# A change to a kernel

A Trainium2 kernel in Tile. Each change is traced through the code before it is run; then its result is given, and at the end why.

## The inputs

From the reference program:

~~~python
D_MODEL = 1024
BATCH = 1
SEQ = 256
DEPTH = 2
CTX_LEN = 256
GRID_W = 64
N_MIXERS = 2
FFN_DIM = 2816
N_FOURIER_GROUPS = 4
FOURIER_GROUP_DIM = D_MODEL // N_FOURIER_GROUPS
RET_HEADS = 4
RET_QK_DIM = D_MODEL // RET_HEADS
RET_V_DIM = 2 * D_MODEL // RET_HEADS
RET_QK_TOTAL = RET_HEADS * RET_QK_DIM
RET_V_TOTAL = RET_HEADS * RET_V_DIM
RET_IN_DIM = 2 * RET_QK_TOTAL + 2 * RET_V_TOTAL
RET_CHUNK = 128
ROPE_BASE = 10000.0
N_MOD = 9
NORM_EPS = 1e-6
N_FOURIER_LAYERS = (DEPTH + N_MIXERS - 1) // N_MIXERS
N_RET_LAYERS = DEPTH // N_MIXERS
D_FF = 2816
HG_DK = 128
HG_HEADS = D_MODEL // HG_DK
HG_DV = D_MODEL // HG_HEADS
HG_WK = HG_HEADS * HG_DK
HG_WV = HG_HEADS * HG_DV
HG_CHUNK = 64
ATT_PATTERNS = ((128, 1), (512, 4), (2048, 16))
ATT_GROUPS = 3
ATT_HEADS = 4
ATT_DH = 128
ATT_W = ATT_GROUPS * ATT_HEADS * ATT_DH
ATT_OUT = ATT_HEADS * ATT_DH
ROPE_THETA = 10000.0
EPS = 1e-6
P_IN = sum(SPLIT_SIZES)
_drawn_inputs = setup_inputs
def setup_inputs(seed=0):
    out = dict(first_inputs(seed))
    for name, value in second_inputs(seed + 1).items():
        if name != "x":
            out[name + "_2"] = value
    return out
def setup_inputs(seed=0):
    import zlib
    import numpy as np
    out = dict(_drawn_inputs(seed))
    spreads = {}
    factors = {'ada_b': 2.926,
     'norm_g': 4.055,
     'four_b': 8.0,
     'hgrn_lb_logits_2': 3.436,
     'attn_q_norm_2': 8.0,
     'attn_k_norm_2': 8.0}
    for name, (base, spread) in spreads.items():
        noise = np.random.default_rng([zlib.crc32(name.encode()), seed]).standard_normal(out[name].shape)
        drawn = base * np.exp(spread * noise) if base else spread * noise
        out[name] = __import__('jax').numpy.asarray(drawn.astype(out[name].dtype))
    for name, factor in factors.items():
        out[name] = (out[name] * factor).astype(out[name].dtype)
    return out
~~~

## The kernel

This version passes the check below. Parts that the changes do not touch are left out, as marked.

~~~python
import numpy as np
from collections import deque
from contextlib import ExitStack
import concourse.bass as bass
import concourse.tile as tile
from concourse import mybir
from concourse._compat import with_exitstack
F32 = mybir.dt.float32
F32R = mybir.dt.float32r
I32 = mybir.dt.int32
U8 = mybir.dt.uint8
AF = mybir.ActivationFunctionType
OP = mybir.AluOpType
# ... lines 14 to 16 left out
KT = 8
N1 = 512
N2 = 256
# ... lines 20 to 22 left out
NRAW = 4
NSLOT = 44
# ... lines 25 to 34 left out
def const_tables():
# ... lines 36 to 59 left out
    ss = np.concatenate([-s, s], axis=1).astype(f)
    t["arope"] = np.stack([cc, ss], axis=0).reshape(2, 2, 128, 128).transpose(2, 0, 1, 3).copy()
# ... lines 62 to 70 left out
    for h in (1, 2, 4, 8, 16):
        hm.append((p // (2 * h) == q // (2 * h)) & (p % (2 * h) < h) & (q % (2 * h) >= h))
    t["hmask"] = np.stack(hm).transpose(1, 0, 2).astype(f)
    return t
class Ker:
    def __init__(self, tc, I, out, plan):
        self.tc, self.nc, self.I, self.out = tc, tc.nc, I, out
        self.V, self.A, self.T = self.nc.vector, self.nc.scalar, self.nc.tensor
        self.free = deque(range(NSLOT))
        self.where = {}
# ... lines 81 to 94 stand in the diff
    def pools(self, ctx):
        tc = self.tc
        self.cst = ctx.enter_context(tc.tile_pool(name="cst", bufs=1))
        self.raw = ctx.enter_context(tc.tile_pool(name="raw", bufs=NRAW))
        self.wsp = ctx.enter_context(tc.tile_pool(name="wsp", bufs=3))
        self.tmpp = ctx.enter_context(tc.tile_pool(name="tmpp", bufs=4))
        self.ar = ctx.enter_context(tc.tile_pool(name="ar", bufs=1))
        self.stp = ctx.enter_context(tc.tile_pool(name="stp", bufs=2))
        self.psp = ctx.enter_context(tc.tile_pool(name="psp", bufs=NMM, space=PSUM))
        self.pax = ctx.enter_context(tc.tile_pool(name="pax", bufs=8 - NMM, space=PSUM))
    def alloc(self, shape, dt=F32):
        i = self.free.popleft()
        self.uid += 1
        t = self.ar.tile(shape, dt, name=f"s{i}_{self.uid}", tag=f"s{i}")
        self.where[id(t)] = (i, t)
        self.peak = max(self.peak, NSLOT - len(self.free))
        return t
    def rel(self, *ts):
        for t in ts:
            i, _ = self.where.pop(id(t))
            self.free.append(i)
    def tmp(self, shape, dt=F32):
        return self.tmpp.tile(shape, dt, name="tmp", tag="tmp")
    def mm(self, shape=(128, 512)):
        return self.psp.tile(list(shape), F32, name="mm", tag="mm")
    def aux(self, shape=(128, 512)):
        return self.pax.tile(list(shape), F32, name="aux", tag="aux")
# ... lines 122 to 127 stand in the diff
        self.rawt[i] = (t, v, n)
    def _split(self, i):
        src, raw = self.plan[i]
        if raw:
            return
        t, v, n = self.rawt.pop(i)
# ... lines 134 to 148 stand in the diff
                if self.wsplit >= (self.wget if self.hold is None else self.hold) + 3:
                    break
                self._split(self.nspl)
                self.wsplit += 1
            self.nspl += 1
    def resume(self):
        self.splim = None
        if self.plan is not None:
            self.flush()
            self.pump()
    def get(self, src, raw=False):
        self.asked.append((src, raw))
        i = self.nget
        self.nget += 1
        if self.plan is None:
            return (self.nc, self.nc) if not raw else self.nc
# ... lines 165 to 179 stand in the diff
                f()
        elif self.bg:
            if not self.quiet:
# ... lines 183 to 188 stand in the diff
        self.quiet = False
    def defer(self, fn):
        self.pend.append(fn)
    def flush(self):
        while self.pend:
            self.pend.popleft()()
    def mm3(self, ps, ah, al, bh, bl, first, last):
        T = self.T
        T.matmul(ps, ah, bh, start=first, stop=False)
        T.matmul(ps, ah, bl, start=False, stop=False)
        T.matmul(ps, al, bh, start=False, stop=last)
    def split_to(self, h, l, src):
        self.A.activation(h, src, AF.Copy)
        self.V.tensor_sub(l, src, h.bitcast(F32))
    def rsqrt(self, ms, n):
        V = self.V
        t = self.tmpp.tile([128, 3, n], F32, name="nw", tag="nw", bufs=3)
        h, y, a = t[:, 0], t[:, 1], t[:, 2]
        V.tensor_scalar(h, ms, EPS, -0.5, OP.add, OP.mult)
        V.tensor_scalar(y.bitcast(I32), h.bitcast(I32), -0.5, float(0x5f3759df - 2 ** 30 - 2 ** 22), OP.mult,
                        OP.add)
        for _ in range(3):
            V.tensor_mul(a, y, y)
            V.tensor_mul(a, a, h)
            V.scalar_tensor_tensor(y, a, 1.5, y, OP.add, OP.mult)
        return y
class Split:
    def __init__(self, K, nt, n):
        self.K, self.n, self.per = K, n, 512 // n
        self.hs, self.ls = [], []
        self.grow(nt)
    def grow(self, nt):
        K, n = self.K, self.n
        cnt = -(-nt // self.per)
        self.hs += [K.alloc([128, self.per, n], F32R) for _ in range(cnt)]
        self.ls += [K.alloc([128, self.per, n], F32R) for _ in range(cnt)]
    def h(self, k, a=0, b=None):
        return self.hs[k // self.per][:, k % self.per, a:b or self.n]
    def l(self, k, a=0, b=None):
        return self.ls[k // self.per][:, k % self.per, a:b or self.n]
    def rel(self):
        self.K.rel(*[t for t in self.hs + self.ls if t is not None])
    def rel_k(self, k):
        self.K.rel(self.hs[k], self.ls[k])
        self.hs[k] = self.ls[k] = None
class Many:
    def __init__(self, K, nt, n, dt=F32):
        self.K, self.n, self.per = K, n, 512 // n
        cnt = -(-nt // self.per)
        self.ts = [K.alloc([128, self.per, n], dt) for _ in range(cnt)]
    def __call__(self, k, a=0, b=None):
        return self.ts[k // self.per][:, k % self.per, a:b or self.n]
    def rel(self):
        self.K.rel(*self.ts)
# ... lines 243 to 252 left out
class Model(Ker):
    def consts(self):
        nc, V = self.nc, self.V
# ... lines 256 to 268 left out
        self.rb = self.cst.tile([128, N2], F32, name="rb")
# ... lines 270 to 280 left out
    def ada_first(self, ch):
        V, A, T = self.V, self.A, self.T
        w = self.I["ada_n"].rearrange("(k p) m -> p k m", p=128)
        pa = self.aux([128, 256])
        for k in range(0, KT, 2):
            r = self.get(w[:, k:k + 2, ch * D:(ch + 1) * D], raw=True)
# ... lines 287 to 292 left out
        A.activation(sb, pa, AF.Copy)
# ... lines 294 to 298 left out
        for s in range(2):
            src = pt.rearrange("p i (j q) -> p i j q", j=4)[:, :, :, s]
            V.tensor_tensor(m[:, :, :, s], src, bias, OP.add)
        self.ada_use(0, ch)
    def ada_use(self, l, ch):
        V = self.V
        g = ch // 3
        if ch % 3 == 1:
            ng = self.v("norm_g", 24 * l + 8 * g)
            for s in range(2):
                V.scalar_tensor_tensor(self.ca[:, 8 * g:8 * g + 8, s], self.mod[:, 8 * ch:8 * ch + 8, s],
                                       1.0, ng, OP.add, OP.mult)
# ... lines 311 to 313 left out
    def ada_begin(self):
        self.cb = []
        for n in ("c", "c_ctx"):
            t = [self.alloc([128, 512]) for _ in range(2)]
            src = self.I[n + "_row"]
            for i in range(2):
                self.nc.scalar.dma_start(t[i], bass.AP(tensor=src.tensor, offset=src.offset + 512 * i,
                                                       ap=[[0, 128], [1, 512]])
                                         if self.plan is not None else None)
            self.cb.append(t)
        self.bg.append(lambda: [self.A.activation(t, t, AF.Silu) for tt in self.cb for t in tt])
    def ada_steps(self, l, ch):
        V = self.V
        ns = 2 if (l == 0 or ch < 5) else 1
        st = {}
        def part(q, j):
            def f():
                if j == 0:
                    row = 9216 * l + 1024 * ch + 256 * q
                    src = self.I["ada_t"][row:row + 256].rearrange("(j p) k -> p j k", p=128)
                    st["r"] = self.get(src, raw=True)
                    if q == 0:
                        st["a"] = self.stp.tile([128, 8, 2, 2], F32, name="ada", tag="ada", bufs=2)
                r, a = st["r"], st["a"]
                for s in range(ns):
                    for i in range(2):
                        jk = self.tmpp.tile([128, 512], mybir.dt.bfloat16, name="jb", tag="jb", bufs=1)
                        V.scalar_tensor_tensor(jk, r[:, j, 512 * i:512 * i + 512], 1.0, self.cb[s][i],
                                               OP.mult, OP.mult, accum_out=a[:, 2 * q + j, s, i:i + 1])
                if q == 3 and j == 1:
                    for s in range(ns):
                        m = self.mod[:, 8 * ch:8 * ch + 8, s]
                        V.tensor_add(m, a[:, :, s, 0], a[:, :, s, 1])
                        V.tensor_add(m, m, self.v("ada_b", 72 * l + 8 * ch))
                    self.ada_use(l, ch)
            return f
        return [f for q in range(4) for f in (part(q, 0), part(q, 1)) + ((None,) if q % 2 else ())]
    def stat(self, d, c, sqs=None, scale=None, keep=False):
# ... lines 352 to 357 left out
        if scale is None:
            self.A.activation(q, src, AF.Square)
        else:
            self.A.activation(q, src, AF.Square, scale=scale)
# ... lines 362 to 378 left out
    def norm_steps(self, g, s, H, wait=0, gap=2, per=2, xa=None):
        V, A = self.V, self.A
# ... lines 381 to 384 left out
        def tiles(d0, d1):
            def f():
                if d0 == 0:
                    st["pb"] = self.aux([128, 256])
                    self.bcast(st["pb"], st["r"], 256)
                for d in range(d0, d1):
                    sc, b = self.ca[:, 8 * g + d, s:s + 1], self.mod[:, 24 * g + d, s:s + 1]
                    h, l = H.h(d, c.start, c.stop), H.l(d, c.start, c.stop)
                    if xa:
                        t = xa(d)
                        V.tensor_mul(t, t, st["pb"])
                        A.activation(h, t, AF.Identity, bias=b)
                        self.flush()
                        self.defer(lambda t=t, h=h, l=l, b=b: V.scalar_tensor_tensor(
                            l, t, b, h.bitcast(F32), OP.add, OP.subtract))
                        continue
                    t = self.tmp([128, 256])
                    V.tensor_mul(t, self.x[:, d, c], st["pb"])
                    A.activation(h, t, AF.Identity, scale=sc, bias=b)
                    f = self.tmp([128, 256])
                    V.tensor_scalar(f, t, sc, b, OP.mult, OP.add)
                    self.flush()
                    self.defer(lambda f=f, h=h, l=l: V.tensor_sub(l, f, h.bitcast(F32)))
                if d1 == KT:
                    self.flush()
                    if xa:
                        xa.rel()
            return f
        return [None] * wait + [one] + [None] * (gap - 1) + [tiles(d, d + per) for d in range(0, KT, per)]
    def gemm_t(self, ps, u, X, m, c, k0, k1, first, last, j0=0):
        wh, wl = u
        for k in range(k0, k1):
            e = slice(128 * m, 128 * m + 128)
            self.mm3(ps, wh[:, k - k0, e], wl[:, k - k0, e], X.h(k - j0, c.start, c.stop),
                     X.l(k - j0, c.start, c.stop), first and k == k0, last and k == k1 - 1)
    def gemm_n(self, ps, u, X, tt, k0=0, k1=KT):
        wh, wl = u
        for k in range(k0, k1):
            c0 = 128 * tt
            self.mm3(ps, X.h(k, c0, c0 + 128), X.l(k, c0, c0 + 128), wh[:, k - k0], wl[:, k - k0],
                     k == k0, k == k1 - 1)
    def ffn2s(self, H, wg, wu, wd, gate, g_next, mid=None, late=(1, 1, 4)):
        both = slice(0, N1)
        Gs = {}
        def up(f0, f1):
            G = Gs[f0] = Split(self, f1 - f0, N1)
            for f in range(f0, f1, 2):
                ug = self.getw(wg, 0, KT, 128 * f, 128 * f + 256)
                pg = [self.mm() for _ in range(2)]
                if f == 0:
                    self.hold = self.wget
                    uu = self.getw(wu, 0, KT, 128 * f, 128 * f + 256)
                    pu = [self.mm() for _ in range(2)]
                    for c in STREAM:
                        for u, p in ((ug, pg), (uu, pu)):
                            for m in range(2):
                                self.gemm_t(p[m][:, c], u, H, m, c, 0, KT, True, True)
                                self.tick()
                        self.drain_urgent()
                    self.hold = None
                    for m in range(2):
                        self.ffn_act(G, m, pg[m], pu[m], N1)
                    continue
                for m in range(2):
                    self.gemm_t(pg[m], ug, H, m, both, 0, KT, True, True)
                    self.tick()
                uu = self.getw(wu, 0, KT, 128 * f, 128 * f + 256)
                for m in range(2):
                    pu = self.mm()
                    self.gemm_t(pu, uu, H, m, both, 0, KT, True, True)
                    self.ffn_act(G, f - f0 + m, pg[m], pu, N1)
                    self.tick()
            self.flush()
        def down(f0, f1):
            G = Gs[f0]
            ks = ((f0, f0 + 5), (f0 + 5, f1)) if f1 - f0 > 8 else ((f0, f1),)
            for mp in range(4):
                pd = [self.mm() for _ in range(2)]
                for k0, k1 in ks:
                    u = self.getw(wd, k0, k1, 256 * mp, 256 * mp + 256)
                    for m in range(2):
                        self.gemm_t(pd[m], u, G, m, both, k0, k1, k0 == f0, k1 == f1, f0)
                        if k1 == f1:
                            self.resid(2 * mp + m, pd[m], gate, both)
                        self.tick()
            G.rel()
# ... lines 471 to 474 left out
        H.rel()
# ... lines 476 to 478 left out
        H = self.by_stream(Gs[18], 18, wd, gate, g_next, None, late)
        Gs[18].rel()
        return H
    def resid(self, d, ps, gate, c):
        for s in range(2):
            e = slice(max(c.start, STREAM[s].start), min(c.stop, STREAM[s].stop))
            if e.start < e.stop:
                self.V.scalar_tensor_tensor(self.x[:, d, e], ps[:, e.start - c.start:e.stop - c.start],
                                            gate(d, s), self.x[:, d, e], OP.mult, OP.add)
    def by_stream(self, G, f0, w, gate, g_next, evac=None, late=(1, 1, 4)):
        us = [self.getw(w, f0, f0 + 4, 0, 512)]
        self.hold = self.wget
        us.append(self.getw(w, f0, f0 + 4, 512, 1024))
        H = None
        self.quiet = True
        for s, c in enumerate(STREAM):
            xa = Many(self, KT, N2)
            for d in range(KT):
                ps = self.mm([128, 256])
                self.gemm_t(ps, us[d // 4], G, d % 4, c, f0, f0 + 4, True, True, f0)
                (evac or (lambda d, ps, c: self.resid(d, ps, gate, c)))(d, ps, c)
                self.stat(d, c)
                self.A.activation(xa(d), self.x[:, d, c], AF.Copy, scale=self.ca[:, 8 * g_next + d, s:s + 1])
                self.tick()
                if s == 1 and d == 3:
                    self.hold = None
            if s == 0:
                H = Split(self, KT, N1)
                self.urgent.extend(self.norm_steps(g_next, 0, H, 2, 2, xa=xa))
        self.drain_urgent()
        self.quiet = True
        self.urgent.extend(self.norm_steps(g_next, 1, H, *late, xa=xa))
        return H
    HALVES = ((0, 12), (12, 22))
    def ffn(self, X, wg, wu, wd, resid, after=None, shift=False):
        n = N2 + 2 if shift else N2
        cx, c = slice(0, n), slice(0, N2)
        for hi, (f0, f1) in enumerate(self.HALVES):
            G = Split(self, f1 - f0, N2)
            for f in range(f0, f1, 2):
                ug = self.getw(wg, 0, KT, 128 * f, 128 * f + 256)
                pg = [self.mm([128, n]) for _ in range(2)]
                for m in range(2):
                    self.gemm_t(pg[m], ug, X, m, cx, 0, KT, True, True)
                    self.tick()
                uu = self.getw(wu, 0, KT, 128 * f, 128 * f + 256)
                for m in range(2):
# ... lines 526 to 529 left out
                    self.ffn_act(G, f - f0 + m, pg[m], pu, N2, self.rb, shift)
                    self.tick()
# ... lines 532 to 535 left out
            for mp in range(4):
                pd = [self.mm([128, N2]) for _ in range(2)]
                if hi == 1 and mp == 3:
                    self.splim = self.nget + 3
                for k0, k1 in ((f0, km), (km, f1)):
                    u = self.getw(wd, k0, k1, 256 * mp, 256 * mp + 256)
                    for m in range(2):
                        self.gemm_t(pd[m], u, G, m, c, k0, k1, k0 == f0, k1 == f1, f0)
                        if k1 == f1:
                            resid(2 * mp + m, pd[m])
                            if after and hi == 1:
                                after(2 * mp + m)
                            self.tick()
            self.resume()
            G.rel()
    def ffn_act(self, G, f, pg, pu, n, rb=None, shift=False):
        V, A = self.V, self.A
        sg = self.tmp([128, n])
        g = self.tmp([128, n])
        if rb is None:
            A.activation(sg, pg, AF.Silu)
# ... lines 557 to 590 left out
    def fourier(self, H, g_next):
        V, A, T = self.V, self.A, self.T
        th, tl, sh, sl = self.dft
        Ys = [Split(self, 0, N2) for _ in range(2)]
        steps = [(g, s) for s in range(2) for g in range(4)]
        UV = {}
        def one(g, s):
            uh = [self.alloc([128, 512], F32R) for _ in range(2)]
            ul = [self.alloc([128, 512], F32R) for _ in range(2)]
            for tt in range(2):
                ps = self.mm()
                for dt in range(2):
                    k, c = 2 * g + dt, 256 * s + 128 * tt
                    self.mm3(ps, H.h(k, c, c + 128), H.l(k, c, c + 128), th[dt], tl[dt], dt == 0, dt == 1)
                self.split_to(uh[tt], ul[tt], ps)
                self.tick()
            UV[g, s] = (uh, ul)
            if s == 1:
                H.rel_k(2 * g)
                H.rel_k(2 * g + 1)
        def two(g, s):
            uh, ul = UV.pop((g, s))
            Y = Ys[s]
            Y.grow(2)
            for mt in range(2):
# ... lines 616 to 623 left out
                self.tick()
            self.rel(*uh, *ul)
        for i, (g, s) in enumerate(steps):
# ... lines 627 to 630 left out
            if i:
                two(*steps[i - 1])
        two(*steps[-1])
# ... lines 634 to 636 left out
        gate = lambda d, s: self.mod[:, 40 + d, s:s + 1]
        for i in range(2):
            u = self.getw(w, 0, 4, 512 * i, 512 * i + 512)
            for m in range(4):
# ... lines 641 to 643 left out
                self.resid(4 * i + m, ps, gate, slice(0, N1))
                self.tick()
        def evac(d, ps, c):
            s = c.start // 256
            t = self.tmp([128, 256])
            V.tensor_scalar(t, ps, self.v("four_b", d, 1), gate(d, s), OP.add, OP.mult)
# ... lines 650 to 653 left out
        H = self.by_stream(Shift, 4, w, None, g_next, evac)
        for Y in Ys:
            Y.rel()
        return H
    def ret_prep(self):
        nc, V = self.nc, self.V
        self.rr = [self.alloc([128, 2, 256]) for _ in range(2)]
# ... lines 661 to 666 left out
        nc.scalar.dma_start(t[:, 0], bass.AP(tensor=src.tensor, offset=src.offset, ap=[[0, 128], [1, 8]])
                            if self.plan is not None else None)
# ... lines 669 to 673 left out
    def ret_mask(self, hd):
        V, A = self.V, self.A
# ... lines 676 to 687 left out
        A.activation(mc, self.dist, AF.Exp, bias=nd256[:, f], scale=nd[:, f])
        t2 = self.tmp([128, 2, 256])
        A.activation(t2, self.dist, AF.Exp, bias=nd256[:, b], scale=pd[:, b])
# ... lines 691 to 693 left out
        V = self.V
# ... lines 695 to 701 left out
    def retention(self, H, before, after):
        V, A, T = self.V, self.A, self.T
        wi, wo = self.I["ret_w_in"][0], self.I["ret_w_out"][0]
        gate = lambda d, s: self.mod[:, 40 + d, s:s + 1]
        def out_proj(hd, O, last):
            for mp in range(2):
                u = self.getw(wo, 4 * hd, 4 * hd + 4, 512 * mp, 512 * mp + 512)
                for m in range(4):
                    ps = self.mm([128, 256])
                    self.gemm_t(ps, u, O, m, LAT, 0, 4, True, True)
                    self.resid(4 * mp + m, ps, gate, LAT)
                    if last:
                        after(4 * mp + m)
                    self.tick()
# ... lines 716 to 718 left out
        for hd in range(4):
            uq = self.getw(wi, 0, KT, 256 * hd, 256 * hd + 256)
            pq = [self.mm([128, 256]) for _ in range(2)]
            for m in range(2):
                self.gemm_t(pq[m], uq, H, m, LAT, 0, KT, True, True)
                self.tick()
# ... lines 725 to 729 left out
            yr, sg = [], []
            for q in range(2):
                c = 4096 + 512 * hd + 256 * q
                ug = self.getw(wi, 0, KT, c, c + 256)
                sg.append(self.alloc([128, 2, 256]))
                for m in range(2):
                    ps = self.mm([128, 256])
                    self.gemm_t(ps, ug, H, m, LAT, 0, KT, True, True)
                    A.activation(sg[q][:, m], ps, AF.Silu)
                    self.tick()
            self.drain_urgent()
            uk = self.getw(wi, 0, KT, 1024 + 256 * hd, 1280 + 256 * hd)
            pk = [self.mm() for _ in range(2)]
            for m in range(2):
                self.gemm_t(pk[m], uk, H, m, slice(0, N1), 0, KT, True, True)
                self.tick()
# ... lines 746 to 748 left out
            for m in range(2):
                A.activation(c32[:, m], pk[m][:, 256:], AF.Copy, scale=1.0 / 16)
            kh = [self.alloc([128, 2, 256], F32R) for _ in range(2)]
            kl = [self.alloc([128, 2, 256], F32R) for _ in range(2)]
# ... lines 753 to 755 left out
            def v_unit(q):
                c = 2048 + 512 * hd + 256 * q
                uv = self.getw(wi, 0, KT, c, c + 256)
                vh = [self.alloc([128, 2, 256], F32R) for _ in range(2)]
                vl = [self.alloc([128, 2, 256], F32R) for _ in range(2)]
                for tt in range(4):
                    ps = self.mm([128, 256])
                    self.gemm_n(ps, uv, H, tt)
                    self.split_to(vh[tt // 2][:, tt % 2], vl[tt // 2][:, tt % 2], ps)
                    self.tick()
                return vh, vl
            def y_unit(v):
                vh, vl = v
                y = self.alloc([128, 2, 256])
                for e in range(2):
# ... lines 771 to 776 left out
                    A.activation(y[:, e], ps, AF.Copy)
                yr.append(y)
                self.rel(*vh, *vl)
            v0 = v_unit(0)
            Ph = [self.alloc([128, 2, 256], F32R) for _ in range(2)]
            Pl = [self.alloc([128, 2, 256], F32R) for _ in range(2)]
# ... lines 783 to 799 left out
            if hd == 3:
                H.rel()
                before()
            self.rel(*Ph, *Pl)
            O = self.gnorm(yr, sg)
# ... lines 805 to 810 left out
    def gnorm(self, yr, sg):
        V, A, T = self.V, self.A, self.T
# ... lines 813 to 829 left out
        def s3():
            pb = self.aux([128, 256])
            self.bcast(pb, st["mu"], 256)
            sq = [self.tmp([128, 2, 256]) for _ in range(2)]
# ... lines 834 to 839 left out
            for i in range(2):
                V.tensor_mul(yr[i], yr[i], sg[i])
# ... lines 842 to 844 left out
        def s5():
# ... lines 846 to 851 left out
            self.rel(*yr, *sg)
        s1()
        self.urgent.extend([None, s2, None, s3, None, None, s4, s5])
        return O
    def shifted_begin(self, g):
        self.X = Split(self, KT, N2 + 2)
        self.Xg = lambda d: self.ca[:, 8 * g + d, 0:1]
        for d in range(KT):
            b = self.mod[:, 24 * g + d, 0:1].to_broadcast([128, 2])
            self.A.activation(self.X.h(d, N2), b, AF.Copy)
            self.V.tensor_sub(self.X.l(d, N2), b, self.X.h(d, N2).bitcast(F32))
    def final_begin(self):
        V = self.V
        self.X = Split(self, KT, N2)
# ... lines 866 to 868 left out
        self.sq2 = self.alloc([128, N2])
# ... lines 870 to 872 left out
    def final_end(self):
        self.flush()
        V = self.V
# ... lines 876 to 887 left out
        def two():
            pb = self.aux([128, N2])
            self.bcast(pb, self.rt, N2)
            self.A.activation(self.rb, pb, AF.Copy)
        def three():
            pb = self.aux([128, N2])
            self.bcast(pb, st["r1"], N2)
# ... lines 895 to 897 left out
        self.urgent.extend([one, None, two, three])
        return self.X
    def pre_begin(self, name, l):
        self.X = Split(self, KT, N2)
        self.Xg = lambda d: self.v(name, 8 * l + d, 1)
    def pre(self, d):
        x, g = self.x[:, d, LAT], self.Xg(d)
        h, l = self.X.h(d, 0, N2), self.X.l(d, 0, N2)
        self.A.activation(h, x, AF.Copy, scale=g)
        self.flush()
        self.defer(lambda: self.V.scalar_tensor_tensor(l, x, g, h.bitcast(F32), OP.mult, OP.subtract))
        self.stat(d, LAT, keep=True)
    def pre_end(self):
# ... lines 911 to 915 left out
        def two():
            pb = self.aux([128, N2])
            self.bcast(pb, self.rt, N2)
            self.A.activation(self.rb, pb, AF.Copy)
        self.urgent.extend([one, None, two])
        return self.X
    def b2_consts(self):
        nc, V, A = self.nc, self.V, self.A
# ... lines 924 to 929 left out
        t = [self.alloc([128, 3, 128]) for _ in range(2)]
# ... lines 931 to 947 left out
        V.tensor_sub(self.lb[:, 0], w[:, 1], w[:, 1])
        V.tensor_sub(self.lb[:, 1], w[:, 3], w[:, 1])
        self.onw = self.cst.tile([128, 2, 8], F32, name="onw")
        V.tensor_scalar(self.onw.rearrange("p l k -> p (l k)"), self.v("hgrn_out_norm_2", 0, 16), 0.5, None, OP.mult)
# ... lines 952 to 958 stand in the diff
        ps = self.mm([128, 2, 256])
        for m in range(2):
            self.gemm_t(ps[:, m], u, X, m, LAT, 0, KT, True, True)
            self.tick()
        return ps
    def unit_n(self, X, n, off):
        c = self.COLS[n] + off
        u = self.getw(self.w_in, 0, KT, c, c + 256)
        ps = self.mm([128, 2, 256])
        for tt in range(2):
            self.gemm_n(ps[:, tt], u, X, tt)
            self.tick()
        return ps
    def by_r(self, dst, ps):
        self.V.tensor_tensor(dst, ps, self.rb[:, None, :].to_broadcast([128, 2, 256]), OP.mult)
# ... lines 974 to 979 stand in the diff
        for i, n in enumerate(("attn_q_norm_2", "attn_k_norm_2")):
            src = self.I[n][l]
            self.nc.scalar.dma_start(gq[i].rearrange("p g d -> p (g d)"),
                                     bass.AP(tensor=src.tensor, offset=src.offset, ap=[[0, 128], [1, 384]])
# ... lines 984 to 1012 stand in the diff
            for h in range(2):
                ps = self.mm([128, 2, 256])
# ... lines 1015 to 1028 stand in the diff
                self.splim = self.nget + 2
            u = self.getw(I["w_out_2"][l], 0, KT, 256 * mp, 256 * mp + 256)
            for m in range(2):
                ps = self.mm([128, 256])
                self.gemm_t(ps, u, Mg, m, LAT, 0, KT, True, True)
                d = 2 * mp + m
                V.tensor_add(self.x[:, d, :N2], ps, self.x[:, d, :N2])
                self.pre(d)
        self.resume()
        Mg.rel()
        return self.pre_end()
    def hgrn_in(self, l, p, X):
        V, A = self.V, self.A
        L, S, k, q, v, gt = [self.alloc([128, 2, 256]) for _ in range(6)]
        def hf(ps):
# ... lines 1044 to 1046 left out
            def f():
                for m in range(2):
                    d = 2 * p + m
                    V.tensor_scalar(z[:, m], z[:, m], self.olb[:, l, d:d + 1], self.lb[:, l, d:d + 1], OP.mult,
                                    OP.add)
                V.tensor_scalar(k, z, -1.0, 1.0, OP.mult, OP.add)
# ... lines 1053 to 1064 stand in the diff
            self.drain_urgent()
            hf(pf)
            hq(pq)
        else:
            hf(self.unit_t(X, "hf", 256 * p))
            hq(self.unit_t(X, "hq", 256 * p))
        ps = self.unit_n(X, "hi", 256 * p)
        for tt in range(2):
            A.activation(v[:, tt], ps[:, tt], AF.Copy, scale=self.rth[:, tt:tt + 1])
        ps = self.unit_t(X, "hg", 256 * p)
# ... lines 1075 to 1082 stand in the diff
        st = {}
        def halves(t, h):
            w = t.rearrange("p a (n two h) -> p (a n) two h", two=2, h=h)
            return w[:, :, 0, :], w[:, :, 1, :]
        def prep(i):
# ... lines 1088 to 1090 left out
                st["k", i] = self.alloc([128, 2, 256])
            qt, kt = st["q", i % 2], st["k", i % 2]
            if i < 2:
                A.activation(qt, L, AF.Exp)
                A.activation(kt, S, AF.Exp)
# ... lines 1096 to 1103 stand in the diff
                sl, _ = halves(S, h)
                n = 256 // h
                V.tensor_add(sl, sl, hi[:, :, h - 1:h].to_broadcast([128, n, h]))
                V.tensor_add(hi, hi, lo[:, :, h - 1:h].to_broadcast([128, n, h]))
        def prod(i):
# ... lines 1109 to 1118 left out
        def merge(i):
            ps = st.pop(("p", i))
            if i < 0:
                self.rel(k)
                c = 256 + 128 * (p % 2)
                st["at"] = self.x[:, 0:6, c:c + 128].rearrange("p (a i) t -> p a i t", a=2)
            at = st["at"]
            dg = at[:, :, 0:3:2, :]
            if i < 0:
                for a in range(2):
                    V.tensor_tensor(dg[:, a], ps[:, a], self.hm0[:, None, :].to_broadcast([128, 2, 128]),
                                    OP.mult)
            elif LEV[i] <= 16:
                for a in range(2):
                    V.copy_predicated(dg[:, a], self.hm[:, i + 1, None, :].to_broadcast([128, 2, 128]), ps[:, a])
            elif LEV[i] < 128:
                h = LEV[i]
                for r in range(0, 128, 2 * h):
                    A.activation(dg[r:r + h, :, :, r + h:r + 2 * h], ps[r:r + h, :, :, r + h:r + 2 * h], AF.Copy)
            else:
                A.activation(at[:, :, 1, :], ps[:, :, 0, :], AF.Copy)
        def out1():
            at = st["at"]
            self.rel(L, S, q, *[st.pop((c, i)) for c in "qk" for i in range(2)])
# ... lines 1143 to 1148 left out
            A.activation(o, po, AF.Copy)
# ... lines 1150 to 1153 left out
        def out2():
# ... lines 1155 to 1158 left out
            V.tensor_mul(st["o"], st["o"], gt)
            self.rel(gt)
        def out3():
# ... lines 1162 to 1166 left out
            h, lo = self.oa.hs[p], self.oa.ls[p]
            for a in range(2):
                w = self.onw[:, l, 2 * p + a:2 * p + a + 1]
                A.activation(h[:, a], o[:, a], AF.Copy, scale=w)
                V.scalar_tensor_tensor(lo[:, a], o[:, a], w, h[:, a].bitcast(F32), OP.mult, OP.subtract)
            self.rel(o)
        steps = []
        for i in range(-1, 10):
            def step(i=i):
                if 0 <= i - 1 < 8 or i == 0:
# ... lines 1177 to 1183 stand in the diff
    def attn_in(self, l, p, X):
        V, A = self.V, self.A
        self.uid += 1
        ss = self.stp.tile([128, 2, 3, 2, 2], F32, name="ss", tag="ss")
        QR = {}
        for kind in range(2):
            for g in range(3):
                tb = self.alloc([128, 2, 2, 128])
                gg = self.gq[kind][:, g, None, :]
# ... lines 1193 to 1197 left out
                ps = self.unit_n(X, ("aq", "ak")[kind], 512 * g + 256 * p)
                p4 = ps.rearrange("p t (h d) -> p t h d", h=2)
                for tt in range(2):
                    for hd in range(2):
                        jk = self.tmpp.tile([128, 128], F32, name="jk", tag="jk", bufs=2)
                        A.activation(jk, p4[:, tt, hd], AF.Square, accum_out=ss[:, kind, g, tt, hd:hd + 1])
# ... lines 1204 to 1212 left out
                QR[kind, g] = qr
        vv = []
        for g in range(3):
            ps = self.unit_n(X, "av", 512 * g + 256 * p)
            v = self.alloc([128, 2, 256])
# ... lines 1218 to 1224 stand in the diff
        QT = {}
        def norm():
            rt = self.rt
            w = self.stp.tile([128, 3, 2], F32, name="aw", tag="aw")
            V.tensor_mul(w[:, 0], rt, rt)
            V.tensor_scalar(w[:, 0], w[:, 0], 1.0 / 128, None, OP.mult)
            s4 = ss.rearrange("p k g t h -> p (k g) t h")
            V.tensor_tensor(s4, s4, w[:, 0, None, :, None].to_broadcast([128, 6, 2, 2]), OP.mult)
            y = self.rsqrt(ss.rearrange("p k g t h -> p (k g t h)"), 24)
# ... lines 1234 to 1236 left out
        def diag(kind, g):
            def f():
                qr = QR[kind, g]
                V.tensor_tensor(qr, qr, ss[:, kind, g, :, :, None].to_broadcast([128, 2, 2, 128]), OP.mult)
            return f
        def turn(kind, g):
            def f():
                qr = QR.pop((kind, g))
                pt = self.mm([128, 2, 2, 128])
                for hd in range(2):
                    for tt in range(2):
                        T.transpose(pt[:, hd, tt], qr[:, tt, hd], self.ident)
                self.rel(qr)
                t = self.alloc([128, 2, 256])
                A.activation(t, pt.rearrange("p h t q -> p h (t q)"), AF.Copy)
                QT[kind, g] = t
            return f
        BL = ((0, 0, 1), (1, 0, 0), (1, 1, 1))
        def scores(hd):
            def f():
                sm = [self.alloc([128, 3, 128]) for _ in range(3)]
                mx = self.stp.tile([128, 8], F32, name="mx", tag="mx")
                for i, (tb, sb, mk) in enumerate(BL):
                    ps = self.mm([128, 3, 128])
                    for g in range(3):
                        T.matmul(ps[:, g], QT[0, g][:, hd, 128 * tb:128 * tb + 128],
                                 QT[1, g][:, hd, 128 * sb:128 * sb + 128], start=True, stop=True)
                    V.tensor_tensor_reduce(sm[i].rearrange("p g s -> p (g s)"), ps.rearrange("p g s -> p (g s)"),
                                           self.amask[:, mk].rearrange("p g s -> p (g s)"), 1.0, -3e38,
                                           OP.add, OP.max, mx[:, i:i + 1])
                V.tensor_tensor(mx[:, 1:2], mx[:, 1:2], mx[:, 2:3], OP.max)
                V.tensor_scalar(mx[:, 0:2], mx[:, 0:2], -1.0, None, OP.mult)
                st["sm", hd], st["mx", hd] = sm, mx
            return f
        def soft(hd):
            def f():
                sm, mx = st["sm", hd], st["mx", hd]
                for i in range(3):
                    w = sm[i].rearrange("p g s -> p (g s)")
                    tb = min(i, 1)
                    A.activation(w, w, AF.Exp, bias=mx[:, tb:tb + 1], accum_out=mx[:, 3 + i:4 + i])
                V.tensor_add(mx[:, 4:5], mx[:, 4:5], mx[:, 5:6])
                V.reciprocal(mx[:, 6:8], mx[:, 3:5])
                for i in range(3):
                    V.tensor_scalar(sm[i], sm[i], mx[:, 6 + min(i, 1):7 + min(i, 1)], None, OP.mult)
                if hd == 1:
                    self.rel(*QT.values())
            return f
        def turnp(hd):
            def f():
                sm = st.pop(("sm", hd))
                pt = []
                for i, (tb, sb, mk) in enumerate(BL):
                    ps = self.mm([128, 3, 128])
                    for g in range(3):
                        T.transpose(ps[:, g], sm[i][:, g], self.ident)
                    t = self.alloc([128, 3, 128])
                    A.activation(t, ps, AF.Copy)
                    pt.append(t)
                self.rel(*sm)
                st["pt", hd] = pt
            return f
        def outs(hd):
            def f():
                if hd == 0:
                    st["po"] = self.aux([128, 2, 256])
                po, pt = st["po"], st.pop(("pt", hd))
                c = slice(128 * hd, 128 * hd + 128)
                for g in range(3):
                    T.matmul(po[:, hd, :128], vv[g][:, 0, c], pt[0][:, g], start=g == 0, stop=g == 2)
                for g in range(3):
                    for i in (1, 2):
                        T.matmul(po[:, hd, 128:], vv[g][:, i - 1, c], pt[i][:, g],
                                 start=(g == 0 and i == 1), stop=(g == 2 and i == 2))
                self.rel(*pt)
                if hd == 1:
                    self.ob.grow(2)
                    self.split_to(self.ob.hs[p], self.ob.ls[p], po)
                    self.rel(*vv)
            return f
        steps = [norm]
        order = [(k, g) for g in range(3) for k in range(2)]
# ... lines 1319 to 1325 stand in the diff
        a = np.ascontiguousarray(a).reshape(-1, 128)
        return a.T
    vecs = np.concatenate([cols(inp[n]) for n, _ in VEC], axis=1)
    xT = np.concatenate([np.asarray(inp["x"])[0].T, np.asarray(inp["ctx"])[0].T], axis=1)
# ... lines 1330 to 1348 left out
def body(M, stop):
# ... lines 1350 to 1359 left out
    H = Split(M, KT, N1)
    steps = M.norm_steps(0, 0, H)
    M.ada_first(0)
    steps[0]()
    M.ada_first(1)
    M.urgent.extend(steps[1:])
    M.drain_urgent()
    M.urgent.extend(M.norm_steps(0, 1, H, gap=1, per=4))
    half = [lambda d, s, j=j: M.cm[:, 8 * j + d, s:s + 1] for j in range(2)]
    for ch in range(2, 8):
        M.bg.extend(M.ada_steps(0, ch))
    H = M.ffn2s(H, *w(0, 0), half[0], 1, M.dft_load, (5, 2, 2))
    if upto == 0:
        return dump()
    H = M.fourier(H, 2)
    if upto == 1:
        return dump()
    for l, ch in ((0, 8), (1, 0), (1, 1), (1, 2), (1, 3)):
        M.bg.extend(M.ada_steps(l, ch))
    H = M.ffn2s(H, *w(0, 1), half[1], 0)
    if upto == 2:
        return dump()
    for ch in range(4, 9):
        M.bg.extend(M.ada_steps(1, ch))
    H = M.ffn2s(H, *w(1, 0), half[0], 1, M.ret_prep, (2, 1, 4))
    while M.bg:
        M.tick()
# ... lines 1387 to 1389 left out
    M.retention(H, lambda: M.shifted_begin(2), M.pre)
# ... lines 1391 to 1404 left out
    for l in range(2):
# ... lines 1406 to 1419 left out
        else:
            M.ffn(X, *ww(2), M.resid_half, lambda d: M.nc.sync.dma_start(ov[:, d], M.x[:, d, :N2]))
@with_exitstack
def program(ctx, tc, I, out, stop=None):
    M = Model(Dummy(), I, out, None)
    M.cst = M.raw = M.wsp = M.tmpp = M.ar = M.stp = M.psp = M.pax = Dummy()
    body(M, stop)
    plan = M.asked
    M = Model(tc, I, out, plan)
# ... lines 1429 to 1431 left out
    if DEBUG:
        print("slots used", M.peak)
DEBUG = False
def kernel(**inputs):
# ... lines 1436 to 1439 left out
    I = {n: nc.dram_tensor("in_" + n, a.shape, mybir.dt.from_np(a.dtype), kind="ExternalInput").ap()
         for n, a in arrays.items()}
    out = nc.dram_tensor("out_xT", (D, N2), F32, kind="ExternalOutput").ap()
# ... lines 1443 to 1446 left out
~~~

## The check

Each version is built for the chip and then run in the instruction-level simulator with its race detector on. The run must end, and the outputs must be finite and agree with the reference within bounds. A version can fail by a data race, a semaphore race, a deadlock, NaN or inf, wrong values, a read of memory that it has not written, or a refusal by the build. The simulator fills memory that was never written with NaN and refuses most reads of bytes that still belong to an earlier tile. Tile gives a tile its slot at its first write; tiles of one tag take their slots in the order in which the code first writes them, while other ready work may be reordered; a deadlock over slots is found when the kernel is built. The race detector takes semaphore waits and drains, with what follows from them, as order. Queue order serves between TensorE's matmuls and transposes, except in the row-tile case below; on another engine it does not order a compute instruction's write after an earlier compute instruction's read, whatever the distance. It also counts as data races, when nothing orders them, two engines on one PSUM bank and 32-partition quadrant, reads included; two matmuls from different row tiles of one tiling mode into one bank and quadrant; and two Pool instructions in which different Q7 cores both read or both write the same 16 partitions, the cores being counted from each operand's start partition. A wait on an engine's compute instruction covers its earlier compute instructions. Most reads of SBUF or PSUM bytes last written under another tensor's name are refused, padding included.

## Change 1, to the kernel above

~~~diff
--- before.py
+++ after.py
@@ -81,14 +81,16 @@
         self.peak = 0
         self.plan = plan
         self.asked = []
+        self.nraw, self.rawi = NRAW, 0
         self.ndma = self.nspl = self.nget = 0
         self.wget, self.wsplit, self.hold = -1, 0, None
         self.rawt, self.splt = {}, {}
         self.bg = deque()
         self.urgent = deque()
         self.pend = deque()
-        self.soon = deque()
-        self.peaks = []
+        self.subs = deque()
+        self.chains = []
+        self.turn = 0
         self.uid = 0
         self.quiet = False
         self.splim = None
@@ -122,6 +124,7 @@
     def _dma(self, i):
         src, raw = self.plan[i]
         t = self.raw.tile([128, 2048], F32, name="raw", tag="raw")
+        self.rawi = (self.rawi + 1) % self.nraw
         n = src.shape[1] * src.shape[2]
         v = t[:, :n].rearrange("p (k c) -> p k c", k=src.shape[1])
         self.nc.sync.dma_start(v, src)
@@ -134,15 +137,18 @@
         wh = self.wsp.tile([128, 2048], F32R, name="wh", tag="wh")
         wl = self.wsp.tile([128, 2048], F32R, name="wl", tag="wl")
         self.A.activation(wh[:, :n], t[:, :n], AF.Copy)
-        self.V.tensor_sub(wl[:, :n], t[:, :n], wh[:, :n].bitcast(F32))
+        self.subs.append((i, lambda: self.V.tensor_sub(wl[:, :n], t[:, :n], wh[:, :n].bitcast(F32))))
         k = src.shape[1]
         self.splt[i] = (wh[:, :n].rearrange("p (k c) -> p k c", k=k),
                         wl[:, :n].rearrange("p (k c) -> p k c", k=k))
+    def flush_subs(self):
+        while self.subs:
+            self.subs.popleft()[1]()
     def pump(self):
-        while self.ndma < min(len(self.plan), self.nget + NRAW):
+        while self.ndma < min(len(self.plan), self.nget + self.nraw):
             self._dma(self.ndma)
             self.ndma += 1
-        while self.nspl < min(self.ndma, self.nget - 1 + NRAW):
+        while self.nspl < min(self.ndma, self.nget - 1 + self.nraw):
             if not self.plan[self.nspl][1]:
                 if self.splim is not None and self.nspl >= self.splim:
                     break
@@ -165,15 +171,16 @@
         assert self.plan[i] == (src, raw) or str(self.plan[i]) == str((src, raw))
         if not raw:
             self.wget += 1
+        self.flush_subs()
         self.pump()
+        if self.subs and self.subs[0][0] <= i:
+            self.flush_subs()
         if raw:
             return self.rawt.pop(i)[1]
         return self.splt.pop(i)
     def getw(self, w, k0, k1, c0, c1):
         return self.get(w.rearrange("(k p) m -> p k m", p=128)[:, k0:k1, c0:c1])
     def tick(self):
-        while self.soon:
-            self.soon.popleft()()
         if self.urgent:
             f = self.urgent.popleft()
             if f:
@@ -183,6 +190,18 @@
                 f = self.bg.popleft()
                 if f:
                     f()
+        elif self.chains:
+            self.turn += 1
+            n = len(self.chains)
+            if n > 1 or self.turn % self.LONE == 0:
+                self.advance(self.turn % min(n, self.WIDE))
+        self.flush_subs()
+    LONE, WIDE = 1, 2
+    def advance(self, i):
+        c = self.chains[i]
+        c.popleft()()
+        if not c:
+            self.chains.pop(i)
     def drain_urgent(self):
         while self.urgent:
             self.tick()
@@ -952,7 +971,7 @@
         self.olb = self.cst.tile([128, 2, 8], F32, name="olb")
         V.tensor_scalar(self.olb, self.lb, -1.0, 1.0, OP.mult, OP.add)
     COLS = dict(hq=0, hf=1024, hi=2048, hg=3072, aq=4096, ak=5632, av=7168, ga=8704, gb=9728)
-    MIX = (("H", 0), ("H", 1), ("A", 0), ("H", 2), ("H", 3), ("A", 1), ("G", 0))
+    MIX = (("H", 0), ("A", 0), ("H", 1), ("H", 2), ("A", 1), ("H", 3), ("G", 0))
     def unit_t(self, X, n, off):
         c = self.COLS[n] + off
         u = self.getw(self.w_in, 0, KT, c, c + 256)
@@ -974,6 +993,8 @@
     def mixer(self, l, X):
         V, A, T, I = self.V, self.A, self.T, self.I
         self.w_in = I["w_in_2"][l]
+        if self.nraw == NRAW:
+            self.nraw, self.rawi = NRAW - 1, self.rawi % (NRAW - 1)
         self.oa = Split(self, 0, N2)
         self.ob = Split(self, 0, N2)
         gq = [self.alloc([128, 3, 128]) for _ in range(2)]
@@ -984,29 +1005,32 @@
                                      if self.plan is not None else None)
         self.gq = gq
         for kind, p in self.MIX:
-            self.peaks.append((kind, p, NSLOT - len(self.free))) if DEBUG else 0
             if kind == "H":
                 self.hgrn_in(l, p, X)
             elif kind == "A":
                 self.attn_in(l, p, X)
             else:
                 self.rel(*gq)
-                sg = [Many(self, KT, N2) for _ in range(2)]
+                wide = self.raw.tile([128, 4, 2, N2], F32, name="gate", tag=f"raw{NRAW - 1}")
+                sg = [[wide[:, mp] for mp in range(4)], []]
                 for b in range(2):
                     for mp in range(4):
                         ps = self.unit_t(X, ("ga", "gb")[b], 256 * mp)
-                        t = sg[b].ts[mp]
+                        if b:
+                            sg[b].append(self.alloc([128, 2, N2]))
+                        t = sg[b][mp]
                         self.by_r(t, ps)
                         A.activation(t, t, AF.Tanh, scale=0.5)
         X.rel()
-        while self.bg:
-            self.tick()
+        while self.chains:
+            self.turn += 1
+            self.advance(self.turn % min(len(self.chains), 2))
         for mp in range(4):
             u = self.getw(I["w_branch_a_2"][l], 0, KT, 256 * mp, 256 * mp + 256)
             ps = self.mm([128, 2, 256])
             for m in range(2):
                 self.gemm_t(ps[:, m], u, self.oa, m, LAT, 0, KT, True, True)
-            V.scalar_tensor_tensor(sg[0].ts[mp], sg[0].ts[mp], 1.0, ps, OP.add, OP.mult)
+            V.scalar_tensor_tensor(sg[0][mp], sg[0][mp], 1.0, ps, OP.add, OP.mult)
         Mg = Split(self, KT, N2)
         for mq in range(2):
             u = self.getw(I["w_branch_b_2"][l], 0, 4, 512 * mq, 512 * mq + 512)
@@ -1015,14 +1039,13 @@
                 for m in range(2):
                     self.gemm_t(ps[:, m], u, self.ob, 2 * h + m, LAT, 0, 4, True, True)
                 mp = 2 * mq + h
-                V.scalar_tensor_tensor(sg[1].ts[mp], sg[1].ts[mp], 1.0, ps, OP.add, OP.mult)
-                V.tensor_add(sg[0].ts[mp], sg[0].ts[mp], sg[1].ts[mp])
-                A.activation(Mg.hs[mp], sg[0].ts[mp], AF.Copy, scale=0.5)
-                V.scalar_tensor_tensor(Mg.ls[mp], sg[0].ts[mp], 0.5, Mg.hs[mp].bitcast(F32), OP.mult, OP.subtract)
+                V.scalar_tensor_tensor(sg[1][mp], sg[1][mp], 1.0, ps, OP.add, OP.mult)
+                V.tensor_add(sg[0][mp], sg[0][mp], sg[1][mp])
+                A.activation(Mg.hs[mp], sg[0][mp], AF.Copy, scale=0.5)
+                V.scalar_tensor_tensor(Mg.ls[mp], sg[0][mp], 0.5, Mg.hs[mp].bitcast(F32), OP.mult, OP.subtract)
         self.oa.rel()
         self.ob.rel()
-        sg[0].rel()
-        sg[1].rel()
+        self.rel(*sg[1])
         self.pre_begin("ffn2_norm_2", l)
         for mp in range(4):
             if mp == 3:
@@ -1053,12 +1076,12 @@
                 V.tensor_scalar(S, k, 1.2e-38, None, OP.max)
                 A.activation(L, z, AF.Ln)
                 A.activation(S, S, AF.Ln)
-            self.soon.append(f)
+            f()
         def hq(ps):
             self.by_r(q, ps)
             s = self.tmp([128, 2, 256])
             A.activation(s, q, AF.Tanh, scale=0.5)
-            self.soon.append(lambda: V.scalar_tensor_tensor(q, s, 1.0, q, OP.add, OP.mult))
+            V.scalar_tensor_tensor(q, s, 1.0, q, OP.add, OP.mult)
         if p == 0:
             pf = self.unit_t(X, "hf", 256 * p)
             pq = self.unit_t(X, "hq", 256 * p)
@@ -1075,8 +1098,8 @@
         self.by_r(gt, ps)
         s = self.tmp([128, 2, 256])
         A.activation(s, gt, AF.Tanh, scale=0.5)
-        self.soon.append(lambda: V.scalar_tensor_tensor(gt, s, 1.0, gt, OP.add, OP.mult))
-        self.bg.extend(self.hgrn_steps(l, p, L, S, k, q, v, gt))
+        V.scalar_tensor_tensor(gt, s, 1.0, gt, OP.add, OP.mult)
+        self.chains.append(deque(self.hgrn_steps(l, p, L, S, k, q, v, gt)))
     def hgrn_steps(self, l, p, L, S, k, q, v, gt):
         V, A, T = self.V, self.A, self.T
         LEV = (1, 2, 4, 8, 16, 32, 64, 128)
@@ -1096,8 +1119,6 @@
             else:
                 A.activation(halves(qt, h)[1], halves(L, h)[1], AF.Exp)
                 A.activation(halves(kt, h)[0], halves(S, h)[0], AF.Exp)
-            if i >= 1:
-                merge(i - 2)
             V.tensor_mul(halves(qt, h)[1], halves(qt, h)[1], halves(q, h)[1])
             if h < 128:
                 lo, hi = halves(L, h)
@@ -1177,7 +1198,7 @@
                     prod(i - 1)
                 if 0 <= i < 8:
                     prep(i)
-                if i >= 8:
+                if i >= 1:
                     merge(i - 2)
             steps.append(step)
         return steps[1:] + [out1, out2, out3]
@@ -1218,7 +1239,7 @@
             for tt in range(2):
                 A.activation(v[:, tt], ps[:, tt], AF.Copy, scale=self.rt[:, tt:tt + 1])
             vv.append(v)
-        self.bg.extend(self.attn_steps(p, ss, QR, vv))
+        self.chains.append(deque(self.attn_steps(p, ss, QR, vv)))
     def attn_steps(self, p, ss, QR, vv):
         V, A, T = self.V, self.A, self.T
         st = {}
@@ -1319,7 +1340,7 @@
         steps.append(lambda: (diag(*order[0])(), diag(*order[1])()))
         for i, o in enumerate(order):
             steps.append(lambda i=i, o=o: (turn(*o)(), diag(*order[i + 2])() if i + 2 < 6 else None))
-        steps += [scores(0), soft(0), scores(1), turnp(0), soft(1), outs(0), turnp(1), outs(1)]
+        steps += [scores(0), soft(0), turnp(0), scores(1), outs(0), soft(1), turnp(1), outs(1)]
         return steps
 def small_inputs(inp):
     def cols(a):
~~~

### Trace

1. Hunks in order.
- `__init__`: adds `nraw`, `rawi`, `subs`, `chains`, `turn`; drops `soon`, `peaks`.
- `_dma`: advances `rawi`; the tile keeps `tag="raw"`.
- `_split`: the `tensor_sub` into `wl` is deferred through `subs`; tags `raw`, `wh`, `wl`.
- `pump`: lookahead `NRAW` becomes `self.nraw`.
- `get`: flushes `subs` before `pump`, and after it if the head is due.
- `tick`/`advance`: run steps of `chains`, two interleaved; flush `subs`.
- `MIX`: new order H0, A0, H1, H2, A1, H3, G.
- `mixer`: `nraw` 4 to 3; new tile `wide` [128,4,2,256] fp32 in pool `raw`, `tag="raw3"`; `sg[1]` allocated piecewise; chains drained at the end.
- `hgrn_in`: three deferred pieces run at once; steps go to `chains`.
- `hgrn_steps`: `merge(i - 2)` moves from `prep` to the end of the step.
- `attn_in`/`attn_steps`: steps go to `chains`; tail reordered.

2. Deferred `wl`: is it written before its first matmul? `get(i)` calls `flush_subs()`, then `pump()`, which may split i itself. Then `if self.subs and self.subs[0][0] <= i: self.flush_subs()` empties the queue. Entries enter in rising index, so if i is pending the head is ≤ i. `resume()` also pumps; the next `get` flushes first. The `wl` write of i is always traced before `return self.splt.pop(i)`.

3. Does the deferral hold a `raw` slot too long? With `nraw` = 4, `get(i)` sets `nget` = i+1 and issues DMAs up to index i+4, which reuses the slot of raw tile i. If split i happened in an earlier pump, its sub is flushed on entry, before that DMA. If i is split in this pump, the sub follows directly by step 2. The DMA sits on the sync queue and waits for the release; the sub depends on raw tile i, `wh` i and a `wl` slot freed by matmuls traced earlier. No cycle forms. With `nraw` = 3 the lookahead shrinks to i+3 over four slots, which only loosens this.

4. `rawi` is written in `__init__`, `_dma` and `mixer` and read nowhere else. `_dma` still has `self.raw.tile([128, 2048], F32, name="raw", tag="raw")`. No tile of tag `raw3` existed before, so `wide` does not take over one of the four existing buffers: the lowering of `nraw` frees nothing in the pool.

5. What does `wide` cost? The pool is `tc.tile_pool(name="raw", bufs=NRAW)` with `NRAW = 4`, and the call `self.raw.tile([128, 4, 2, N2], F32, name="gate", tag=f"raw{NRAW - 1}")` passes no `bufs`. Tiles of one tag share `bufs` slots sized to the largest; the kernel overrides this where it wants fewer, as in `tag="jb", bufs=1`. One `wide` is 4·2·256·4 = 8192 bytes per partition. The new tag takes 4 × 8192 = 32768 bytes beside the old 32768 of `raw`.

6. SBUF per partition before the change, from printed lines, in bytes.
- `raw`: 4 × 8192 = 32768.
- `wsp`: `wh` and `wl`, 2 × 3 × 8192 = 49152.
- `ar`: 44 tags. `alloc` pops left and `rel` appends right, so every tag is cycled and meets a 2048-byte tile: 90112. `Split(self, KT, N2 + 2)` has `per` = 512 // 258 = 1, tiles of 1032 bytes, below that.
- `tmpp`: `tmp` 4 × 2048 = 8192 (`ffn_act` with n = 512); `jb` 1024; `jk` 2 × 512 = 1024; `nw` at least 3 × 288 = 864.
- `cst`: `x` is indexed `self.x[:, d, c]` over 8 × 512 fp32, 16384; `rb` 1024; `ident` 512; `amask` 2 × 384 × 4 = 3072; `hm` and `hm0` further.
The allocation of `x`, `ident` and `amask` is left out; their sizes follow from their use.
Sum: 32768 + 49152 + 90112 + 8192 + 1024 + 1024 + 864 + 16384 + 1024 + 512 + 3072 = 204128.

7. The Trainium skill, page "SBUF — State Buffer", gives 224 KiB active per partition and about 208 KiB, 212992 bytes, after the descriptor scratch. The passing version at 204128 plus the small constants fits under that. Adding 32768 gives 236896, above 212992 and above the full 229376. The diff leaves `NSLOT = 44` alone, so replacing `Many` for `sg[0]` returns no arena space. Even without the four `cst` items inferred from use, 204128 − 19968 + 32768 = 216928 exceeds 212992. Were the tag given one slot only, the total would be 212320 before `hm`, `mod`, `ca`, the vectors and `stp`, again over. All pools are entered in `pools(ctx)` and stay open together. Finding: the SBUF does not hold the pools; the build runs out of space.

8. Dry pass: `self.raw` is a `Dummy()` there, and `wide[:, mp]` needs it to accept indexing; `M.cst` tiles are indexed on the same object elsewhere, such as `self.mod[:, ...]`. `get` returns before `flush_subs` when `plan is None`, and `tick` flushes an empty queue. The order of `get` calls is equal in both passes, since chain steps call no `get`.

9. Arena slots: with up to two chains open, H holding six tiles plus four `q`/`k` tiles and A holding nine plus its temporaries, `self.free.popleft()` could run empty at trace time. `X` takes 8, `gq` 2, and `oa`, `ob` grow by 2 per finished chain. The peak depends on left-out lines of `hgrn_steps` and `attn_in`; the count cannot be formed. An empty deque would also stop the build.

10. Shared scratch `at`: `c = 256 + 128 * (p % 2)` on `self.x[:, 0:6, c:c + 128]`. H0 and H2 share a region, as do H1 and H3. `advance(self.turn % min(n, self.WIDE))` touches only the first two chains. H0 and H2 never head the list together while A0 or H1 lies between them unfinished; H chains have 13 steps and H0 starts well ahead of H1. H1 and H3 would need H2 and A1 both done before H1, which the alternation does not give. H1 with H2 use columns 384 and 256. No clash.

11. Growth order: `self.oa.hs[p]` needs H chains to grow `oa` in order of p. Equal-length chains taken in list order keep it. A0 finishes before A1 likewise for `self.ob.hs[p]`; `ss` has two slots for two A chains.

12. Moved merge: step i runs `prod(i - 1)`, `prep(i)`, then `merge(i - 2)` for i ≥ 1, covering −1 to 7 over i = 1 to 9, the same set as before. `merge(-1)` releases `k` after `prep(1)` rather than inside it. A product waits one step in PSUM while other chains take `mm` or `aux` tiles; `NMM` and `prod` are left out, so a slot deadlock is possible but not shown.

13. Attention tail: `soft(0)`, `turnp(0)`, `outs(0)` and `scores(1)`, `soft(1)`, `turnp(1)`, `outs(1)` keep their order; `QT` is released in `soft(1)`, after `scores(1)`. `po` stays live from `outs(0)` to `outs(1)`, longer than before, with `start=True` per region issued after the previous group stopped.

14. Weighing. The space overrun of steps 5 to 7 is certain on every schedule and met during the build, before any simulation. The empty arena of step 9 would be a build stop too. The PSUM slot deadlock of step 12 is only possible. The forecast is a refusal by the build for lack of SBUF space, caused by the new tag `raw3`.

Verdict before the run: the build refuses it (chance of passing: 3 in 100).

### Result

The version was refused by the build.

~~~text
ValueError: Not enough space for pool "ar" with 88 kb per partition, max_allocated=0 in MemoryType.SB. There was 57.5625 kb per partition left
  Pool allocated at kernel.py:103
  line 1465, in kernel: program(tc, I, out)
~~~

## Trying a fix

Steps 4, 5 and 7 found it: pool `ar` asks 88 kb, 57.5625 kb remain, 30.4375 kb short, against 32 kb for `raw3`. The repair can make `raw3` one existing buffer: one tag per ring position through `rawi`, one slot each; a single extra slot would still add 8 kb.

~~~diff
--- before.py
+++ after.py
@@ -98,5 +98,5 @@
         tc = self.tc
         self.cst = ctx.enter_context(tc.tile_pool(name="cst", bufs=1))
-        self.raw = ctx.enter_context(tc.tile_pool(name="raw", bufs=NRAW))
+        self.raw = ctx.enter_context(tc.tile_pool(name="raw", bufs=1))
         self.wsp = ctx.enter_context(tc.tile_pool(name="wsp", bufs=3))
         self.tmpp = ctx.enter_context(tc.tile_pool(name="tmpp", bufs=4))
@@ -124,5 +124,5 @@
     def _dma(self, i):
         src, raw = self.plan[i]
-        t = self.raw.tile([128, 2048], F32, name="raw", tag="raw")
+        t = self.raw.tile([128, 2048], F32, name="raw", tag=f"raw{self.rawi}")
         self.rawi = (self.rawi + 1) % self.nraw
         n = src.shape[1] * src.shape[2]
~~~

Four tags of one 8192-byte slot return `raw` to 32 kb, leaving 89.5625 kb for `ar` and 1.5625 kb after it, as in the passing version. From any `rawi`, the switch to three tags reuses slots in load order and leaves `raw3` to `wide`. The space fault should close. What it may have hidden remains: `po` holding an `aux` bank across more steps. That rests on left-out lines. Chance of passing: 82 in 100.

The patched version deadlocked.

~~~text
DeadlockException: Deadlock detected!
Tile raw_747 (needed by I-748, InstDMACopy from kernel.py::130) is waiting for a slot of tag 'raw1' of pool 'raw' (bufs=1); all of that tag's slots are held by raw_373.
If the tiles on a line above must be live at the same time, raise bufs= for their tag or give some of them another tag.
  line 1464, in kernel: with tile.TileContext(nc) as tc:
~~~

### A second try, on top of the first

The first try's cause was right and the space fault is gone; its patch fell short and brought this deadlock. `raw_747`, loaded at line 130, may use only the slot of `raw_373`. `part(q, 0)` gets a load i, but `part(q, 1)` reads it a tick later; a weight `get(i + 1)` between them traces `_split` up to i+4. A ring makes load i+4 wait for load i, though splits may have emptied other slots; work behind that split, on a likely chain, then holds back `part(q, 1)`. The shared tag took any free slot. A repair needs any-slot reuse and room for `wide` in the same 32 kb: `wide` joins tag `raw`, whose `bufs` returns to `NRAW`, while `nraw` = 3 leaves three slots for loads.

~~~diff
--- before.py
+++ after.py
@@ -98,5 +98,5 @@
         tc = self.tc
         self.cst = ctx.enter_context(tc.tile_pool(name="cst", bufs=1))
-        self.raw = ctx.enter_context(tc.tile_pool(name="raw", bufs=1))
+        self.raw = ctx.enter_context(tc.tile_pool(name="raw", bufs=NRAW))
         self.wsp = ctx.enter_context(tc.tile_pool(name="wsp", bufs=3))
         self.tmpp = ctx.enter_context(tc.tile_pool(name="tmpp", bufs=4))
@@ -124,5 +124,5 @@
     def _dma(self, i):
         src, raw = self.plan[i]
-        t = self.raw.tile([128, 2048], F32, name="raw", tag=f"raw{self.rawi}")
+        t = self.raw.tile([128, 2048], F32, name="raw", tag="raw")
         self.rawi = (self.rawi + 1) % self.nraw
         n = src.shape[1] * src.shape[2]
@@ -1012,5 +1012,5 @@
             else:
                 self.rel(*gq)
-                wide = self.raw.tile([128, 4, 2, N2], F32, name="gate", tag=f"raw{NRAW - 1}")
+                wide = self.raw.tile([128, 4, 2, N2], F32, name="gate", tag="raw")
                 sg = [[wide[:, mp] for mp in range(4)], []]
                 for b in range(2):
~~~

The tag `raw` again has four shared slots of 8192 bytes, so early loads are placed as in the passing version. At the first write of `wide`, loads up to i+3 are issued and load i is split, so a slot falls free; load i+4 comes after that write, and split i+1 frees its slot. Space stays at 32 kb. The risk is a hidden one: the longer life of `po` in `aux`. Chance of passing: 77 in 100.

The patched version passed the check.

The patch cures both faults: the pools fit and the build meets no deadlock; the patched version was not run on a chip. It keeps the chains, the deferred subtractions and `wide` in `raw`. `wide` now waits for a slot that a load has freed, which the lowering of `nraw` makes room for. The message names the slot's holder, not the chain that held it back. That `raw_373` is a load read by `part(q, 1)` is inferred, and the chain that held it back rests partly on left-out lines of `ffn_act` and stays unproven. The second try's "traces `_split` up to i+4" is only the outer bound of `pump`: the limit `self.wsplit >= (self.wget if self.hold is None else self.hold) + 3` stops the splits at i+3 when loads i+2 to i+4 are all weights, and a `hold` can stop them earlier. The DMA of load i+4 is issued all the same. Nothing reads `rawi` for a tag any longer, so its lines could go.

## Why change 1 failed

Each tag of a pool gets its own `bufs` slots unless the call overrides it, as `tag="jb", bufs=1` does. Before the change, in the printed lines, only `_dma` used the pool, with one tag, so its four slots were its whole cost. `ar` did not grow; it is named because it is the pool that no longer fits. Under the tag `raw`, `wide`, as large as `[128, 2048]` fp32, takes one of the four slots and asks for no new space.

The ring of the first try showed a second rule. With one slot per tag, a load must take the slot of one fixed earlier load, even when another slot is free. Here a raw tile is read in two ticks with `getw` calls possible between them, so loads need not be released in load order. Under one tag with four slots a later load takes whichever slot falls free, and that is what had protected these lines.

On a chip. The build refuses this version, so no program exists and nothing reaches a chip.

The trace in hindsight. Steps 4, 5 and 7 decided it. Step 7 has one false count: "the four `cst` items inferred from use, 204128 − 19968". 19968 is three items (`x`, `ident`, `amask`); with `rb` the four make 20992, giving 215904, still above 212992.

Step 3 is wrong in "which reuses the slot of raw tile i": under one tag with four slots, load i+4 takes any slot that falls free. The first try made that sentence true, and the build deadlocked.

The case of one extra slot, not run, would leave 81.5625 KiB against 88. Steps 9 and 12 rested on left-out lines. Step 9 is also wrong in "with up to two chains open": `WIDE` limits the chains that advance, not those that hold tiles, and by the printed ticks A0 (16 steps), H1 and H2 stand in `chains` together once `hgrn_in` has run for H2. The patched version keeps the same chain code and passes, so neither the empty arena nor the PSUM slot deadlock occurs there.

To carry over. When a change adds a tile to an existing pool, check whether its tag string is already used by another `tile()` call. A new tag costs the size of its largest tile times its `bufs`, which is the pool's unless the call gives its own, to be added to the SBUF total, whatever its name suggests. Splitting a shared tag into tags of one slot each keeps the space but fixes which tile waits for which, so check that no tile's release depends on work that needs the tile waiting for its slot.
